# A change to a kernel

A Trainium2 kernel in Tile for eight cores. Each change is traced through the code before it is run; then its result is given, and at the end why.

## The inputs

From the reference program:

~~~python
D_MODEL = 1024
BATCH = 1
SEQ = 1024
DEPTH = 1
CHUNK = 64
N_META = 16
Q_BLOCK = 128
SB_HEADS = 8
SB_HEAD_DIM = 64
SB_WIDTH = SB_HEADS * SB_HEAD_DIM
SB_SCALE = SB_HEAD_DIM ** -0.5
HG_HEADS = 4
HG_KEY_DIM = 128
HG_VAL_DIM = 128
HG_KEY_WIDTH = HG_HEADS * HG_KEY_DIM
HG_VAL_WIDTH = HG_HEADS * HG_VAL_DIM
HG_SCALE = HG_KEY_DIM ** -0.5
N_BRANCH = 2
SPLIT_SIZES = (SB_WIDTH, SB_WIDTH, SB_WIDTH, SB_WIDTH,
               HG_KEY_WIDTH, HG_KEY_WIDTH, HG_VAL_WIDTH, HG_VAL_WIDTH,
               D_MODEL, D_MODEL)
IN_COLS = sum(SPLIT_SIZES)
EPS = 1e-6
kernel_name = "hybrid_stickbreak_hgrn2_block"
_drawn_inputs = setup_float32
def setup_float32(seed: int = 0) -> dict:
    key = jax.random.key(0)
    ks = jax.random.split(key, 10)
    f32 = jnp.float32
    x = jax.random.normal(ks[0], (BATCH, SEQ, D_MODEL), f32)
    meta = jax.random.normal(ks[1], (N_META, D_MODEL), f32)
    norm_g = 1.0 + 0.02 * jax.random.normal(ks[2], (DEPTH, D_MODEL), f32)
    w_in = jax.random.normal(ks[3], (DEPTH, D_MODEL, IN_COLS), f32) * D_MODEL ** -0.5
    w_sb_out = jax.random.normal(ks[4], (DEPTH, SB_WIDTH, D_MODEL), f32) * SB_WIDTH ** -0.5
    w_hg_out = jax.random.normal(ks[5], (DEPTH, HG_VAL_WIDTH, D_MODEL), f32) * HG_VAL_WIDTH ** -0.5
    w_out = jax.random.normal(ks[6], (DEPTH, D_MODEL, D_MODEL), f32) * D_MODEL ** -0.5
    hg_norm_g = 1.0 + 0.02 * jax.random.normal(ks[7], (DEPTH, HG_VAL_WIDTH), f32)
    hg_lb_logits = 0.1 * jax.random.normal(ks[8], (DEPTH + 1, HG_KEY_WIDTH), f32)
    final_norm_g = 1.0 + 0.02 * jax.random.normal(ks[9], (D_MODEL,), f32)
    return {"x": x, "meta": meta, "norm_g": norm_g, "w_in": w_in, "w_sb_out": w_sb_out,
            "w_hg_out": w_hg_out, "w_out": w_out, "hg_norm_g": hg_norm_g,
            "hg_lb_logits": hg_lb_logits, "final_norm_g": final_norm_g}
def setup_float32(seed=0):
    import zlib
    import numpy as np
    out = dict(_drawn_inputs(seed))
    spreads = {}
    factors = {'meta': 4.542,
     'norm_g': 5.076,
     'hg_norm_g': 8.0,
     'hg_lb_logits': 8.0,
     'final_norm_g': 2.851}
    for name, (base, spread) in spreads.items():
        noise = np.random.default_rng([zlib.crc32(name.encode()), seed]).standard_normal(out[name].shape)
        drawn = base * np.exp(spread * noise) if base else spread * noise
        out[name] = __import__('jax').numpy.asarray(drawn.astype(out[name].dtype))
    for name, factor in factors.items():
        out[name] = (out[name] * factor).astype(out[name].dtype)
    return out
def setup_inputs():
    return {k: jnp.asarray(v).astype(jnp.bfloat16) for k, v in setup_float32(0).items()}
~~~

## The kernel

This version passes the check below.

~~~python
from contextlib import ExitStack
import ml_dtypes
import numpy as np
import concourse.bass as bass
import concourse.tile as tile
from concourse import mybir
F32 = mybir.dt.float32
BF = mybir.dt.bfloat16
I32 = mybir.dt.int32
AF = mybir.ActivationFunctionType
OP = mybir.AluOpType
GROUPS = [list(range(8))]
EPS = 1e-6
NEG = -30000.0
LEVELS = (1, 2, 4, 8, 16)
def input_shard_spec():
    return {
        "hg_norm_g": (None, ("core_a", "core_b")),
        "hg_lb_logits": (None, ("core_a", "core_b")),
    }
def _const_block():
    p = np.arange(128)[:, None]
    c = np.arange(128)[None, :]
    ident = (p == c).astype(np.float32)
    negtri = -(p > c).astype(np.float32)
    negones = -np.ones((128, 128), np.float32)
    maskneg = np.where(p >= c, NEG, 0.0).astype(np.float32)
    q = p % 32
    t = np.arange(32)[None, :]
    ms = [(q == t)]
    for B in LEVELS:
        ms.append((q // (2 * B) == t // (2 * B)) & (q % (2 * B) < B) & (t % (2 * B) >= B))
    return np.concatenate([ident, -ident, negtri, negones, maskneg] + [m.astype(np.float32) for m in ms], axis=1)
def kernel(tc: tile.TileContext, ins: dict, outs: list) -> None:
    nc = tc.nc
    x, meta, w_in = ins["x"], ins["meta"], ins["w_in"]
    out = outs[0]
    consts_d = nc.inline_tensor(_const_block().astype(ml_dtypes.bfloat16), name="cblk")
    fl_np = np.zeros((8, 2), np.float32)
    fl_np[0::2, 0] = 1.0
    fl_np[1::2, 1] = 1.0
    flags_d = nc.inline_tensor(fl_np, name="cflags")
    pid = nc.sync.partition_id()
    hg, half = pid // 2, pid % 2
    with ExitStack() as es:
        es.enter_context(tc.manual_schedule(engines={mybir.EngineType.Activation, mybir.EngineType.PE, mybir.EngineType.DVE, mybir.EngineType.Pool}))
        pid_v = nc.vector.partition_id()
        half_v = pid_v % 2
        cp = es.enter_context(tc.sbuf_pool(name="cp", bufs=1))
        wp = es.enter_context(tc.sbuf_pool(name="wp", bufs=1))
        big = es.enter_context(tc.sbuf_pool(name="big", bufs=1))
        xp = es.enter_context(tc.sbuf_pool(name="xp", bufs=3))
        sm = es.enter_context(tc.sbuf_pool(name="sm", bufs=4))
        wk = es.enter_context(tc.sbuf_pool(name="wk", bufs=3))
        pp = es.enter_context(tc.psum_pool(name="pp", bufs=1))
        def mm_tile(name):
            return pp.tile([128, 512], F32, name=name, tag="mm", bufs=4)
        cst = cp.tile([128, 640 + 192], BF, name="cst")
        ident = cst[:, 0:128]
        negident = cst[:, 128:256]
        negtri = cst[:, 256:384]
        negones = cst[:, 384:512]
        maskneg = cst[:, 512:640]
        gT = cp.tile([128, 8], BF, name="gT")
        nc.gpsimd.dma_start(out=gT[:], in_=ins["norm_g"][0, :].rearrange("(k p) -> p k", p=128))
        def load_cols(dst, start, n):
            nc.sync.dma_start(out=dst, in_=w_in[0, :, bass.ds(start, n)].rearrange("(k p) c -> p k c", p=128))
        xt = [None] * 9
        def load_x(i):
            t = xp.tile([128, 1024], BF, name="xt", tag="xt", bufs=10)
            if i == 4:
                nc.sync.dma_start(out=t[0:16, :], in_=meta[:, :])
            else:
                o = half if i < 4 else 1 - half
                r = i if i < 4 else i - 5
                nc.sync.dma_start(out=t[:], in_=x[0, bass.ds(o * 512 + 128 * r, 128), :])
            xt[i] = t
        wf = wp.tile([128, 8, 128], BF, name="wf", tag="wf")
        wq = wp.tile([128, 8, 128], BF, name="wq", tag="wq")
        wig = wp.tile([128, 8, 256], BF, name="wig", tag="wig")
        wqk = wp.tile([128, 8, 128], BF, name="wqk", tag="wqk")
        wgv = wp.tile([128, 8, 128], BF, name="wgv", tag="wgv")
        load_x(0)
        load_x(1)
        nc.scalar.dma_start(out=cst[:], in_=consts_d[:, :])
        pid_a = nc.scalar.partition_id()
        half_a = pid_a % 2
        load_x(2)
        load_x(3)
        load_cols(wf[:], hg * 128 + 2560, 128)
        lbl = cp.tile([128, 2], BF, name="lbl")
        nc.sync.dma_start(out=lbl[:], in_=ins["hg_lb_logits"].rearrange("a k -> k a"))
        gv = cp.tile([128, 128], BF, name="gv")
        nc.sync.dma_start(out=gv[:], in_=ins["hg_norm_g"][0:1, :].broadcast_to([128, 128]))
        load_x(4)
        load_x(5)
        load_x(6)
        load_x(7)
        load_x(8)
        load_cols(wq[:], hg * 128 + 2048, 128)
        load_cols(wig[:, :, 0:128], hg * 128 + 3072, 128)
        load_cols(wig[:, :, 128:256], hg * 128 + 3584, 128)
        load_cols(wqk[:, :, 0:64], pid * 64, 64)
        load_cols(wqk[:, :, 64:128], pid * 64 + 512, 64)
        load_cols(wgv[:, :, 0:64], pid * 64 + 1536, 64)
        load_cols(wgv[:, :, 64:128], pid * 64 + 1024, 64)
        flg = cp.tile([128, 2], F32, name="flg")
        nc.sync.dma_start(out=flg[:], in_=flags_d[bass.ds(pid, 1), :].broadcast_to([128, 2]))
        wgs = []
        for k in range(4):
            wg = wp.tile([128, 8, 512], BF, name="wg", tag="wg", bufs=4)
            nc.sync.dma_start(out=wg[:], in_=w_in[0, :, 4096 + 512 * k:4608 + 512 * k].rearrange("(k p) c -> p k c", p=128))
            wgs.append(wg)
        wso = wp.tile([128, 4, 1024], BF, name="wso")
        nc.sync.dma_start(out=wso[:], in_=ins["w_sb_out"][0].rearrange("(r p) c -> p r c", p=128))
        who = wp.tile([128, 4, 1024], BF, name="who")
        nc.sync.dma_start(out=who[:], in_=ins["w_hg_out"][0].rearrange("(r p) c -> p r c", p=128))
        def rsqrt_newton(name, x, w):
            z = sm.tile([128, w], F32, name="z" + name, tag="z" + name, bufs=1)
            t = sm.tile([128, w], F32, name="t" + name, tag="t" + name, bufs=1)
            nc.vector.tensor_scalar(out=z[:].bitcast(I32), in0=x.bitcast(I32), scalar1=-0.5, scalar2=1597463007.0, op0=OP.mult, op1=OP.add)
            for k in range(2):
                nc.vector.scalar_tensor_tensor(out=t[:], in0=z[:], scalar=1.0 if k == 0 else 0.25, in1=z[:], op0=OP.mult, op1=OP.mult)
                nc.vector.tensor_tensor(out=t[:], in0=t[:], in1=x, op=OP.mult)
                nc.vector.scalar_tensor_tensor(out=z[:], in0=t[:], scalar=3.0, in1=z[:], op0=OP.subtract, op1=OP.mult)
            return z
        epst = cp.tile([128, 1], F32, name="epst")
        nc.vector.memset(epst[:], EPS)
        nc.scalar.preload_act_table_set("natural_log_exp_and_others")
        gfull = cp.tile([128, 8, 128], BF, name="gfull")
        nc.gpsimd.tensor_copy(out=gfull[:], in_=gT[:].unsqueeze(2).broadcast_to([128, 8, 128]))
        Sf = big.tile([128, 528], F32, name="Sf")
        nc.gpsimd.memset(Sf[:], 1.0)
        AT = big.tile([128, 4, 128], BF, name="AT")
        nc.gpsimd.memset(AT[:], 0.0)
        qb = {}
        kb = {}
        for B in (0,) + LEVELS + (32, 64):
            qb[B] = big.tile([128, 512], BF, name=f"qb{B}", tag=f"qb{B}")
            kb[B] = big.tile([128, 512], BF, name=f"kb{B}", tag=f"kb{B}")
            if B in LEVELS:
                nc.gpsimd.memset(qb[B][:], 0.0)
                nc.gpsimd.memset(kb[B][:], 0.0)
        lbd = cp.tile([128, 1], F32, name="lbd")
        nc.gpsimd.tensor_tensor(out=lbd[:], in0=lbl[:, 0:1], in1=lbl[:, 1:2], op=OP.subtract)
        uAB = big.tile([128, 16, 512], BF, name="uAB", tag="u16")
        uA, uB = uAB[:, 0:8, :], uAB[:, 8:16, :]
        uM = big.tile([128, 8, 16], BF, name="uM")
        rows = [16 if i == 4 else 128 for i in range(9)]
        xst, ptt = {}, {}
        ssb = sm.tile([128, 9], F32, name="ssb", tag="ssb", bufs=1)
        lnb = sm.tile([128, 9], F32, name="lnb", tag="lnb", bufs=1)
        rsb = sm.tile([128, 9], F32, name="rsb", tag="rsb", bufs=1)
        nc.vector.memset(ssb[:, 4:5], 1.0)
        def sumsq(i):
            n = rows[i]
            if i in (1, 7):
                junk = wk.tile([128, 1024], BF, name="junkv", tag="tmp", bufs=3)
                nc.vector.scalar_tensor_tensor(out=junk[0:n, :], in0=xt[i][0:n, :], scalar=1.0 / 1024, in1=xt[i][0:n, :], op0=OP.mult, op1=OP.mult, accum_out=ssb[0:n, i:i + 1])
            else:
                junk = wk.tile([128, 1024], BF, name="junk", tag="junk", bufs=1)
                nc.scalar.activation(out=junk[0:n, :], in_=xt[i][0:n, :], func=AF.Square, scale=1.0 / 32, accum_out=ssb[0:n, i:i + 1])
        def rstd(a, b):
            nc.scalar.activation(out=lnb[:, a:b], in_=ssb[:, a:b], func=AF.Ln, bias=epst[:])
            nc.scalar.activation(out=rsb[:, a:b], in_=lnb[:, a:b], func=AF.Exp, scale=-0.5)
        def scale(i):
            n = rows[i]
            xst[i] = xp.tile([128, 1024], BF, name="xs", tag="xs", bufs=3)
            nc.vector.tensor_scalar(out=xst[i][0:n, :], in0=xt[i][0:n, :], scalar1=rsb[0:n, i:i + 1], scalar2=None, op0=OP.mult)
        def transp(i):
            n = rows[i]
            ptt[i] = pp.tile([128, 8, 128], BF, name="ptr", tag="ptr", bufs=2)
            for k in range(8):
                nc.tensor.transpose(ptt[i][:, k, 0:n], xst[i][0:n, 128 * k:128 * k + 128], ident[0:n, 0:n])
        def evac(i):
            n = rows[i]
            if i == 4:
                dst = uM[:]
            elif i < 4:
                dst = uA[:, :, 128 * i:128 * i + 128]
            else:
                dst = uB[:, :, 128 * (i - 5):128 * (i - 4)]
            nc.vector.tensor_tensor(out=dst, in0=ptt[i][:, :, 0:n], in1=gfull[:, :, 0:n], op=OP.mult)
        warm = wk.tile([128, 512], BF, name="warm", tag="W", bufs=4)
        nc.vector.memset(warm[:], 0.0)
        pw = mm_tile("pw")
        def warm_up(k):
            for _ in range(k):
                nc.tensor.matmul(pw[:], warm[:, 0:128], warm[:], start=True, stop=True)
        warm_up(11)
        def proj(ps, w, u, n):
            for k in range(8):
                nc.tensor.matmul(ps, w[:, k, :], u[:, k, 0:n], start=(k == 0), stop=(k == 7))
        sumsq(0)
        rstd(0, 1)
        sumsq(2)
        sumsq(1)
        rstd(1, 3)
        scale(0)
        transp(0)
        warm_up(2)
        scale(1)
        transp(1)
        warm_up(2)
        evac(0)
        sumsq(3)
        rstd(3, 4)
        scale(2)
        transp(2)
        warm_up(2)
        evac(1)
        psf = mm_tile("psf")
        scale(3)
        proj(psf[:, 0:256], wf, uA, 256)
        transp(3)
        evac(2)
        sumsq(4)
        sumsq(5)
        sumsq(7)
        rstd(4, 6)
        scale(4)
        transp(4)
        evac(3)
        scale(5)
        for k in range(8):
            nc.tensor.matmul(psf[:, 256:512], wf[:, k, :], uA[:, k, 256:512], start=(k == 0), stop=(k == 7))
        evac(4)
        sumsq(6)
        sumsq(8)
        rstd(6, 9)
        thl = cp.tile([128, 1], F32, name="thl")
        nc.scalar.activation(out=thl[:], in_=lbd[:], func=AF.Tanh, scale=0.5)
        c0 = cp.tile([128, 1], F32, name="c0")
        nc.gpsimd.tensor_scalar(out=c0[:], in0=thl[:], scalar1=0.25, scalar2=0.75, op0=OP.mult, op1=OP.add)
        c1 = cp.tile([128, 1], F32, name="c1")
        nc.gpsimd.tensor_scalar(out=c1[:], in0=thl[:], scalar1=-0.25, scalar2=0.25, op0=OP.mult, op1=OP.add)
        nc1 = cp.tile([128, 1], F32, name="nc1")
        nc.gpsimd.tensor_scalar(out=nc1[:], in0=thl[:], scalar1=0.25, scalar2=-0.25, op0=OP.mult, op1=OP.add)
        gvs = cp.tile([128, 128], BF, name="gvs")
        nc.gpsimd.tensor_scalar(out=gvs[:], in0=gv[:], scalar1=0.5 ** 5 * 128.0 ** -0.5, scalar2=None, op0=OP.mult)
        sig = big.tile([128, 528], F32, name="sig", tag="sig")
        qf = big.tile([128, 512], F32, name="qf")
        transp(5)
        psm = mm_tile("psm")
        proj(psm[:, 0:16], wf, uM, 16)
        nc.scalar.activation(out=sig[:, 16:528], in_=psf[:], func=AF.Tanh, scale=0.5)
        nc.scalar.activation(out=sig[:, 0:16], in_=psm[:, 0:16], func=AF.Tanh, scale=0.5)
        psq = mm_tile("psq")
        proj(psq[:], wq, uA, 512)
        evac(5)
        scale(6)
        transp(6)
        scale(7)
        evac(6)
        scale(8)
        sq = wk.tile([128, 512], F32, name="sq", tag="tmp", bufs=3)
        nc.scalar.activation(out=sq[:], in_=psq[:], func=AF.Tanh, scale=0.5)
        f = big.tile([128, 528], F32, name="f")
        kk = big.tile([128, 528], F32, name="kk")
        nc.scalar.activation(out=kk[:], in_=sig[:], func=AF.Identity, scale=nc1[:], bias=c1[:])
        nc.vector.tensor_scalar(out=f[:], in0=sig[:], scalar1=c1[:], scalar2=c0[:], op0=OP.mult, op1=OP.add)
        nc.gpsimd.tensor_scalar(out=kk[:, 0:16], in0=kk[:, 0:16], scalar1=flg[:, 0:1], scalar2=None, op0=OP.mult)
        nc.vector.scalar_tensor_tensor(out=qf[:], in0=sq[:], scalar=1.0, in1=psq[:], op0=OP.add, op1=OP.mult)
        def level(B):
            a = 0 if B <= 8 else 16
            na = (528 - a) // (2 * B)
            def v(t, off):
                return t[:, off:].rearrange("p (n h b) -> p n h b", h=2, b=B)
            nc.gpsimd.tensor_tensor(out=v(qb[B], 0)[:, :, 1, :], in0=v(qf, 0)[:, :, 1, :], in1=v(f, 16)[:, :, 1, :], op=OP.mult)
            if B == 1:
                nc.vector.tensor_copy(out=v(kb[B], 0)[:, :, 0, :], in_=v(kk, 16)[:, :, 0, :])
            else:
                nc.vector.tensor_tensor(out=v(kb[B], 0)[:, :, 0, :], in0=v(kk, 16)[:, :, 0, :], in1=v(Sf, 16)[:, :, 0, :], op=OP.mult)
            Sv, Pv = v(Sf, a), v(f, a)
            sh = [128, na, B]
            if B == 1:
                nc.vector.tensor_copy(out=Sv[:, :, 0, :], in_=Pv[:, :, 1, :])
            else:
                nc.vector.tensor_tensor(out=Sv[:, :, 0, :], in0=Sv[:, :, 0, :], in1=Pv[:, :, 1, B - 1:B].broadcast_to(sh), op=OP.mult)
            nc.vector.tensor_tensor(out=Pv[:, :, 1, :], in0=Pv[:, :, 1, :], in1=Pv[:, :, 0, B - 1:B].broadcast_to(sh), op=OP.mult)
        inat = big.tile([128, 5, 128], BF, name="inat")
        gn = big.tile([128, 4, 128], BF, name="gn")
        sgvs = []
        def ig_pair(c2):
            ps = mm_tile("psi")
            for c in range(2):
                o = 256 * c2 + 128 * c
                for k in range(8):
                    nc.tensor.matmul(ps[:, 256 * c:256 * c + 256], uA[:, k, o:o + 128], wig[:, k, :], start=(k == 0), stop=(k == 7))
            pv = ps[:].rearrange("p (c w v) -> p c w v", c=2, w=2)
            sgg = wk.tile([128, 256], F32, name="sgg", tag="sgg", bufs=2)
            sgv = sgg[:].rearrange("p (c v) -> p c v", c=2)
            nc.scalar.activation(out=sgv, in_=pv[:, :, 1, :], func=AF.Tanh, scale=0.5)
            nc.scalar.activation(out=inat[:, 1 + 2 * c2:3 + 2 * c2, :], in_=pv[:, :, 0, :], func=AF.Copy)
            sgvs.append((sgv, pv))
        def ig_gate(c2):
            sgv, pv = sgvs[c2]
            nc.vector.scalar_tensor_tensor(out=sgv, in0=sgv, scalar=1.0, in1=pv[:, :, 1, :], op0=OP.add, op1=OP.mult)
        def ig_gn(c2):
            nc.gpsimd.tensor_tensor(out=gn[:, 2 * c2:2 * c2 + 2, :], in0=sgvs[c2][0], in1=gvs[:].unsqueeze(1).broadcast_to([128, 2, 128]), op=OP.mult)
        level(1)
        level(2)
        uO = big.tile([128, 8, 128], BF, name="uO")
        ig_pair(0)
        transp(7)
        ig_gate(0)
        level(4)
        evac(7)
        ig_pair(1)
        transp(8)
        psm = mm_tile("psm")
        for k in range(8):
            nc.tensor.matmul(psm[0:16, 0:128], uM[:, k, :], wig[:, k, 0:128], start=(k == 0), stop=(k == 7))
        nc.scalar.activation(out=inat[0:16, 0, :], in_=psm[0:16, 0:128], func=AF.Copy)
        ig_gate(1)
        evac(8)
        level(8)
        level(16)
        qT = big.tile([64, 1040], BF, name="qT")
        kT = big.tile([64, 1040], BF, name="kT")
        vT = big.tile([64, 1040], BF, name="vT", tag="vT")
        sgT = big.tile([64, 1040], BF, name="sgT")
        sgd = {}
        def sb_qk(u, fa):
            ps = mm_tile("ps")
            proj(ps[:], wqk, u, 512)
            nc.scalar.activation(out=qT[:, bass.ds(fa * 512 + 16, 512)], in_=ps[0:64, :], func=AF.Copy, scale=0.125)
            nc.scalar.activation(out=kT[:, bass.ds(fa * 512 + 16, 512)], in_=ps[64:128, :], func=AF.Copy)
        def sb_gv(u, fa, fv):
            ps = mm_tile("ps")
            proj(ps[:], wgv, u, 512)
            sgm = wk.tile([64, 512], F32, name="sgm", tag="tmp", bufs=3)
            nc.scalar.activation(out=sgm[:], in_=ps[0:64, :], func=AF.Tanh, scale=0.5)
            nc.scalar.activation(out=vT[:, bass.ds(fa * 512 + 16, 512)], in_=ps[64:128, :], func=AF.Copy, scale=0.25)
            return lambda: nc.vector.scalar_tensor_tensor(out=sgT[:, bass.ds(fv * 512 + 16, 512)], in0=sgm[:], scalar=1.0, in1=ps[0:64, :], op0=OP.add, op1=OP.mult)
        sb_qk(uA, half_a)
        level(32)
        fin = sb_gv(uA, half_a, half_v)
        level(64)
        kS = big.tile([128, 528], BF, name="kS")
        nc.vector.tensor_tensor(out=kS[:], in0=kk[:], in1=Sf[:], op=OP.mult)
        Pf = f
        fin()
        qP = big.tile([128, 512], BF, name="qP")
        nc.gpsimd.tensor_tensor(out=qP[:], in0=qf[:], in1=Pf[:, 16:528], op=OP.mult)
        nc.gpsimd.tensor_copy(out=qb[0][:], in_=qf[:])
        nc.gpsimd.tensor_copy(out=kb[0][:], in_=kk[:, 16:528])
        ig_gn(0)
        ig_gn(1)
        sb_qk(uB, 1 - half_a)
        def hg_tile(name):
            return pp.tile([128, 512], F32, name=name, tag="hg", bufs=1)
        fin = sb_gv(uB, 1 - half_a, 1 - half_v)
        nc.vector.tensor_copy(out=uO[:, :, bass.ds(half_v * 64, 64)], in_=uA[:, :, bass.ds(pid_v * 64, 64)])
        nc.vector.tensor_copy(out=uO[:, :, bass.ds(64 - half_v * 64, 64)], in_=uB[:, :, bass.ds(pid_v * 64, 64)])
        a2 = None
        def intra(b0, lv):
            nonlocal a2
            pa = hg_tile("pa") if b0 == 0 else pp.tile([128, 512], F32, name="pa2", tag="pav", bufs=1)
            for bi, B in enumerate(lv):
                for c in range(4):
                    for j in range(4):
                        o = 128 * c + 32 * j
                        nc.tensor.matmul(pa[32 * j:32 * j + 32, 128 * bi + 32 * c:128 * bi + 32 * c + 32], kb[B][:, o:o + 32], qb[B][:, o:o + 32], start=True, stop=True, tile_position=(0, 32 * j))
            nl = len(lv)
            am = wk.tile([128, 4, 4, 32], F32, name="am", tag="tmp", bufs=3)
            mk = cst[:, 640 + 32 * b0:640 + 32 * (b0 + nl)].rearrange("p (l t) -> p l t", t=32).unsqueeze(2).broadcast_to([128, nl, 4, 32])
            nc.vector.tensor_tensor(out=am[:, 0:nl, :, :], in0=pa[:, 0:128 * nl].rearrange("p (l c t) -> p l c t", l=nl, t=32), in1=mk, op=OP.mult)
            if b0 == 0:
                a2 = wk.tile([128, 2, 4, 32], F32, name="a2", tag="sgg", bufs=2)
                nc.gpsimd.tensor_tensor(out=a2[:], in0=am[:, 0:2, :, :], in1=am[:, 2:4, :, :], op=OP.add)
            else:
                nc.gpsimd.tensor_tensor(out=a2[:], in0=a2[:], in1=am[:, 0:2, :, :], op=OP.add)
        def intra_fin():
            for j in range(4):
                sl = slice(32 * j, 32 * j + 32)
                nc.gpsimd.tensor_tensor(out=AT[sl, :, sl], in0=a2[sl, 0, :, :], in1=a2[sl, 1, :, :], op=OP.add)
        def intra_big():
            pa = hg_tile("pa")
            for c in range(4):
                for j in (0, 2):
                    o = 128 * c + 32 * j
                    nc.tensor.matmul(pa[32 * j:32 * j + 32, 32 * c:32 * c + 32], kb[32][:, o:o + 32], qb[32][:, o + 32:o + 64], start=True, stop=True, tile_position=(0, 32 * j))
            for c in range(4):
                o = 128 * c
                nc.tensor.matmul(pa[0:64, 128 + 64 * c:192 + 64 * c], kb[64][:, o:o + 64], qb[64][:, o + 64:o + 128], start=True, stop=True)
            for j in (0, 2):
                nc.vector.tensor_copy(out=AT[32 * j:32 * j + 32, :, 32 * j + 32:32 * j + 64], in_=pa[32 * j:32 * j + 32, 0:128].rearrange("p (c t) -> p c t", t=32))
            nc.vector.tensor_copy(out=AT[0:64, :, 64:128], in_=pa[0:64, 128:384].rearrange("p (c t) -> p c t", t=64))
        LS = {}
        AC = {}
        slots = []
        spare = [(big, "sig"), (wp, "wf"), (wp, "wqk"), (wp, "wgv"), (wp, "wig"), (big, "vT"), (xp, "xs"), (xp, "xs"), (xp, "xs")]
        def half_slot():
            if not slots:
                if spare:
                    pool, tag = spare.pop()
                    pair = pool.tile([128, 1024], BF, name="S" + tag, tag=tag, bufs=3 if tag == "xs" else 1)
                else:
                    pair = xp.tile([128, 1024], BF, name="S", tag="xt", bufs=10)
                slots.extend([pair[:, 512:1024], pair[:, 0:512]])
            return slots.pop()
        Zp = {}
        def scores(g, j):
            t0 = max(16 + 512 * g, 128 * j)
            t1 = 528 + 512 * g
            n = 128 if j < 8 else 16
            ps = mm_tile("pz")
            d1 = min(t1, 128 * j + 128)
            diag = d1 > t0
            nc.tensor.matmul(ps[0:n, 0:t1 - t0], kT[:, 128 * j:128 * j + n], qT[:, t0:t1], start=True, stop=not diag)
            if diag:
                nc.tensor.matmul(ps[0:n, 0:d1 - t0], ident[0:n, 0:n], maskneg[0:n, t0 - 128 * j:d1 - 128 * j], start=False, stop=True)
            Zp[g, j] = (ps, diag, t0, t1 - t0, n)
        def soft(g, j):
            ps, diag, t0, w, n = Zp[g, j]
            S, L = half_slot(), half_slot()
            if g == 0 or diag:
                nc.scalar.activation(out=S[0:n, 0:w], in_=ps[0:n, 0:w], func=AF.Softplus)
                nc.scalar.activation(out=L[0:n, 0:w], in_=ps[0:n, 0:w], func=AF.Softplus, scale=-1.0)
            else:
                spf = wk.tile([128, 512], F32, name="spf", tag="tmp", bufs=3)
                nc.scalar.activation(out=spf[0:n, 0:w], in_=ps[0:n, 0:w], func=AF.Softplus)
                nc.vector.tensor_tensor(out=L[0:n, 0:w], in0=spf[0:n, 0:w], in1=ps[0:n, 0:w], op=OP.subtract)
                nc.gpsimd.tensor_copy(out=S[0:n, 0:w], in_=spf[0:n, 0:w])
            LS[g, j] = (S, L, t0, w, n)
        def accum(g, j):
            S1_, _, u0, uw, un = LS[g, j + 1]
            if (g, j + 1) in AC:
                a = half_slot()
                pa_, pu0, puw = AC[g, j + 1]
                if pu0 > u0:
                    nc.vector.tensor_copy(out=a[:, 0:pu0 - u0], in_=S1_[:, 0:pu0 - u0])
                nc.vector.tensor_tensor(out=a[:, pu0 - u0:uw], in0=S1_[:, pu0 - u0:uw], in1=pa_[:, 0:puw], op=OP.add)
                AC[g, j] = (a, u0, uw)
            elif un < 128:
                a = xp.tile([128, 16], BF, name=f"ac{g}_{j}", tag=f"ac{g}_{j}", bufs=1)
                nc.vector.memset(a[:], 0.0)
                nc.vector.tensor_copy(out=a[0:un, 0:uw], in_=S1_[0:un, 0:uw])
                AC[g, j] = (a, u0, uw)
            else:
                AC[g, j] = (S1_, u0, uw)
        kSn = big.tile([128, 5, 128], BF, name="kSn")
        ptr = pp.tile([128, 8, 128], BF, name="ptb", tag="hg", bufs=1)
        nc.tensor.transpose(ptr[0:16, 0, :], kS[:, 0:16], ident)
        for c in range(4):
            nc.tensor.transpose(ptr[:, 1 + c, :], kS[:, 16 + 128 * c:144 + 128 * c], ident)
        nc.vector.tensor_copy(out=kSn[0:16, 0, :], in_=ptr[0:16, 0, :])
        nc.vector.tensor_copy(out=kSn[:, 1:5, :], in_=ptr[:, 1:5, :])
        psm = mm_tile("psm")
        proj(psm[:, 0:16], wqk, uM, 16)
        proj(psm[:, 16:32], wgv, uM, 16)
        nc.scalar.activation(out=kT[:, 0:16], in_=psm[64:128, 0:16], func=AF.Copy)
        nc.scalar.activation(out=vT[:, 0:16], in_=psm[64:128, 16:32], func=AF.Copy, scale=0.25)
        for j in (3, 2, 1, 0):
            scores(1, j)
        fin()
        pS = hg_tile("pS")
        nc.tensor.matmul(pS[:, 0:128], kSn[0:16, 0, :], inat[0:16, 0, :], start=True, stop=True)
        S1 = big.tile([128, 128], F32, name="S1")
        nc.vector.tensor_copy(out=S1[:], in_=pS[:, 0:128])
        pD = pp.tile([128, 512], F32, name="pD", tag="pav", bufs=1)
        for c in range(4):
            nc.tensor.matmul(pD[:, 128 * c:128 * c + 128], kSn[:, 1 + c, :], inat[:, 1 + c, :], start=True, stop=True)
        D = big.tile([128, 512], F32, name="D")
        nc.vector.tensor_copy(out=D[:], in_=pD[:])
        vn = big.tile([128, 9, 64], BF, name="vn")
        ptv = pp.tile([128, 9, 64], BF, name="ptv", tag="hg", bufs=1)
        for j in range(9):
            n = 128 if j < 8 else 16
            nc.tensor.transpose(ptv[0:n, j, :], vT[:, 128 * j:128 * j + n], ident[0:64, 0:64])
        soft(1, 3)
        cur = S1
        send = big.tile([128, 128], BF, name="send")
        for c in range(4):
            last = 16 + 128 * c + 127
            nx = send if c == 3 else wk.tile([128, 128], F32, name="Sl", tag="Sl", bufs=2)
            nc.vector.scalar_tensor_tensor(out=nx[:], in0=cur[:], scalar=Pf[:, last:last + 1], in1=D[:, 128 * c:128 * c + 128], op0=OP.mult, op1=OP.add)
            cur = nx
            if c > 0:
                soft(1, 3 - c)
        nc.scalar.activation(out=vn[:, 0:8, :], in_=ptv[:, 0:8, :], func=AF.Copy)
        nc.scalar.activation(out=vn[0:16, 8, :], in_=ptv[0:16, 8, :], func=AF.Copy)
        wo = wp.tile([128, 8, 1024], BF, name="wo")
        srecv = big.tile([128, 8, 128], BF, name="srecv")
        with tc.collective(replica_groups=GROUPS, shared_outs=[srecv[:]], sems=1) as cc:
            (r,) = cc.sems
            inc = cc.remote_dma_broadcast_einops(srecv[:], send[:], remote_sem=r, repeat="R p f -> S p R f")
            cc.wait_inc(r, inc, acquire=[srecv[:]])
        nc.vector.tensor_copy(out=wo[:, 0, 0:1], in_=send[:, 0:1])
        nc.sync.dma_start(out=wo[:], in_=ins["w_out"][0].rearrange("(r p) c -> p r c", p=128))
        gfin = cp.tile([128, 1024], BF, name="gfin")
        nc.sync.dma_start(out=gfin[:], in_=ins["final_norm_g"][:].unsqueeze(0).broadcast_to([128, 1024]))
        xown = big.tile([128, 1024], BF, name="xown")
        for g in range(2):
            nc.sync.dma_start(out=xown[64 * g:64 * g + 64, :], in_=x[0, bass.ds(pid * 64 + 512 * g, 64), :])
        sgate = big.tile([128, 16, 128], BF, name="sgate")
        gate_ps = {}
        def gate_mm(c4, lo=0, hi=4):
            if lo == 0:
                gate_ps[c4] = pp.tile([128, 512], F32, name="gps", tag="ptr", bufs=2)
            for c in range(lo, hi):
                for k in range(8):
                    nc.tensor.matmul(gate_ps[c4][:, 128 * c:128 * c + 128], wgs[c4][:, k, 128 * c:128 * c + 128], uO[:, k, :], start=(k == 0), stop=(k == 7))
        def gate_act(c4):
            nc.scalar.activation(out=sgate[:, 4 * c4:4 * c4 + 4, :], in_=gate_ps[c4][:].rearrange("p (c t) -> p c t", t=128), func=AF.Tanh, scale=0.5)
        gate_mm(0)
        intra(0, (0, 1, 2, 4))
        intra(4, (8, 16))
        intra_fin()
        def score(g, j):
            scores(g, j)
            soft(g, j)
        Sc = []
        def hg_state():
            cur = big.tile([128, 128], F32, name="Sin")
            nc.vector.scalar_tensor_tensor(out=cur[:].unsqueeze(1), in0=srecv[:, bass.ds(pid_v // 2 * 2, 1), :], scalar=flg[:, 1:2], in1=S1[:].unsqueeze(1), op0=OP.mult, op1=OP.add)
            for c in range(4):
                sb_ = wk.tile([128, 128], BF, name="Sb", tag="Sb", bufs=4)
                nc.vector.tensor_copy(out=sb_[:], in_=cur[:])
                Sc.append(sb_)
                if c < 3:
                    last = 16 + 128 * c + 127
                    nx = wk.tile([128, 128], F32, name="Sl2", tag="Sl2", bufs=2)
                    nc.vector.scalar_tensor_tensor(out=nx[:], in0=cur[:], scalar=Pf[:, last:last + 1], in1=D[:, 128 * c:128 * c + 128], op0=OP.mult, op1=OP.add)
                    cur = nx
        def hg_out_mm():
            po = hg_tile("po")
            for c in range(4):
                nc.tensor.matmul(po[:, 128 * c:128 * c + 128], AT[:, c, :], inat[:, 1 + c, :], start=True, stop=False)
                nc.tensor.matmul(po[:, 128 * c:128 * c + 128], qP[:, 128 * c:128 * c + 128], Sc[c][:], start=False, stop=True)
            return po
        yhT = big.tile([128, 512], BF, name="yhT", tag="kb1")
        yh = big.tile([128, 4, 128], BF, name="yh", tag="qb1")
        hss = sm.tile([128, 4], F32, name="hss", tag="hss", bufs=1)
        def hg_square(po):
            for c in range(4):
                junk = wk.tile([128, 1024], BF, name="junk", tag="junk", bufs=1)
                nc.scalar.activation(out=junk[:, 0:128], in_=po[:, 128 * c:128 * c + 128], func=AF.Square, scale=0.5 / 128.0, accum_out=hss[:, c:c + 1])
        def hg_norm(po):
            nc.vector.tensor_scalar(out=hss[:], in0=hss[:], scalar1=EPS, scalar2=None, op0=OP.add)
            hsd = rsqrt_newton("h", hss[:], 4)
            for c in range(4):
                nc.vector.scalar_tensor_tensor(out=yh[:, c, :], in0=po[:, 128 * c:128 * c + 128], scalar=hsd[:, c:c + 1], in1=gn[:, c, :], op0=OP.mult, op1=OP.mult)
        def hg_transpose():
            ptr = pp.tile([128, 8, 128], BF, name="ptb", tag="hg", bufs=1)
            for c in range(4):
                nc.tensor.transpose(ptr[:, c, :], yh[:, c, :], ident)
            nc.vector.tensor_copy(out=yhT[:], in_=ptr[:, 0:4, :].rearrange("p c t -> p (c t)"))
        for j in (8, 7, 6, 5):
            score(1, j)
            accum(1, j - 1)
        intra_big()
        gate_mm(1, 0, 1)
        score(1, 4)
        accum(1, 3)
        hg_state()
        gate_mm(1, 1, 2)
        score(0, 4)
        accum(0, 3)
        accum(1, 2)
        score(0, 3)
        accum(0, 2)
        accum(1, 1)
        gate_mm(1, 2, 3)
        score(0, 2)
        accum(0, 1)
        accum(1, 0)
        po = hg_out_mm()
        gate_mm(1, 3, 4)
        score(0, 1)
        accum(0, 0)
        hg_square(po)
        score(0, 0)
        gate_act(0)
        hg_norm(po)
        ysT = wp.tile([64, 8, 2, 64], BF, name="ysT", tag="wq")
        Wt = {}
        def weights(g, j):
            S, L, t0, w, n = LS[g, j]
            pe = mm_tile("pe")
            nc.tensor.matmul(pe[0:n, 0:w], negident[0:n, 0:n], L[0:n, 0:w], start=True, stop=False)
            more = (g, j) in AC
            nc.tensor.matmul(pe[0:n, 0:w], negtri[0:n, 0:n], S[0:n, 0:w], start=False, stop=not more)
            if more:
                a, u0, uw = AC[g, j]
                nc.tensor.matmul(pe[0:n, u0 - t0:w], negones[:, 0:n], a[:, 0:uw], start=False, stop=True)
            Wt[g, j] = wk.tile([128, 512], BF, name="W", tag="W", bufs=4)
            nc.scalar.activation(out=Wt[g, j][0:n, 0:w], in_=pe[0:n, 0:w], func=AF.Exp)
        seq = [(1, j) for j in (4, 3, 2, 1, 0, 5, 6, 7, 8)] + [(0, j) for j in range(5)]
        pavs = {1: pp.tile([128, 512], F32, name="pav", tag="pav", bufs=1)}
        def av(i):
            g, j = seq[i]
            S, L, t0, w, n = LS[g, j]
            first = i == 0 or seq[i - 1][0] != g
            last = i + 1 == len(seq) or seq[i + 1][0] != g
            g0 = 16 + 512 * g
            if first and g == 0:
                pavs[0] = mm_tile("pav0")
            nc.tensor.matmul(pavs[g][0:64, t0 - g0:512], vn[0:n, j, :], Wt[g, j][0:n, 0:w], start=first, stop=last)
            if last:
                nc.vector.tensor_tensor(out=ysT[:, :, g, :], in0=pavs[g][0:64, :].rearrange("p (s t) -> p s t", t=64), in1=sgT[:, 16 + 512 * g:528 + 512 * g].rearrange("p (s t) -> p s t", t=64), op=OP.mult)
        for i in range(len(seq)):
            weights(*seq[i])
            if i == 1:
                gate_act(1)
            if i == 2:
                gate_mm(2)
                hg_transpose()
            if i == 4:
                gate_act(2)
            if i == 6:
                gate_mm(3)
            if i == 8:
                gate_act(3)
            if i >= 2:
                av(i - 2)
        av(len(seq) - 2)
        av(len(seq) - 1)
        nc.scalar.preload_act_table_set("natural_log_exp_and_others")
        yhr = big.tile([128, 8, 64], BF, name="yhr")
        ysr = big.tile([64, 8, 128], BF, name="ysr")
        with tc.collective(replica_groups=GROUPS, shared_outs=[yhr[:], ysr[:]], sems=2) as cc:
            r1, r2 = cc.sems
            i1 = cc.remote_dma_broadcast_einops(yhr[:], yhT[:].rearrange("p (s t) -> p s t", s=8), remote_sem=r1, rearrange="R p S t -> S p R t")
            i2 = cc.remote_dma_broadcast_einops(ysr[:], ysT[:].rearrange("p s g t -> p s (g t)"), remote_sem=r2, rearrange="R p S t -> S p R t")
            cc.wait_inc(r1, i1, acquire=[yhr[:]])
            cc.wait_inc(r2, i2, acquire=[ysr[:]])
        ys2 = big.tile([128, 4, 128], BF, name="ys2")
        ysv = ysr[:].rearrange("p (r two) t -> p r two t", two=2)
        nc.vector.tensor_copy(out=ys2[0:64, :, :], in_=ysv[:, :, 0, :])
        nc.vector.tensor_copy(out=ys2[64:128, :, :], in_=ysv[:, :, 1, :])
        mT = wp.tile([128, 8, 128], BF, name="mT", tag="wqk")
        t2s = []
        pfs = []
        for n2 in range(2):
            pf = pp.tile([128, 512], F32, name=f"pf{n2}", tag="ptr", bufs=2)
            nc.tensor.matmul(pf[:], ident, xown[:, 512 * n2:512 * n2 + 512], start=True, stop=False)
            pfs.append(pf)
        for c2 in range(2):
            p2 = mm_tile("p2")
            for c in range(4):
                ct = 4 * c2 + c
                for r in range(4):
                    nc.tensor.matmul(p2[:, 128 * c:128 * c + 128], who[:, r, 128 * ct:128 * ct + 128], yhr[:, 2 * r:2 * r + 2, :], start=(r == 0), stop=(r == 3))
            t2 = wk.tile([128, 512], BF, name="t2", tag="t2", bufs=2)
            nc.vector.scalar_tensor_tensor(out=t2[:], in0=sgate[:, 8 + 4 * c2:12 + 4 * c2, :].rearrange("p c t -> p (c t)"), scalar=1.0, in1=p2[:], op0=OP.add, op1=OP.mult)
            t2s.append(t2)
        for c2 in range(2):
            p1 = mm_tile("p1")
            for c in range(4):
                ct = 4 * c2 + c
                for r in range(4):
                    nc.tensor.matmul(p1[:, 128 * c:128 * c + 128], wso[:, r, 128 * ct:128 * ct + 128], ys2[:, r, :], start=(r == 0), stop=(r == 3))
            t1 = wk.tile([128, 512], BF, name="t1", tag="t1", bufs=1)
            nc.vector.scalar_tensor_tensor(out=t1[:], in0=sgate[:, 4 * c2:4 * c2 + 4, :].rearrange("p c t -> p (c t)"), scalar=1.0, in1=p1[:], op0=OP.add, op1=OP.mult)
            nc.vector.tensor_tensor(out=mT[:, 4 * c2:4 * c2 + 4, :].rearrange("p c t -> p (c t)"), in0=t1[:], in1=t2s[c2][:], op=OP.add)
        for c2 in range(2):
            for n2 in range(2):
                for ct in range(4 * c2, 4 * c2 + 4):
                    nc.tensor.matmul(pfs[n2][:], mT[:, ct, :], wo[:, ct, 512 * n2:512 * n2 + 512], start=False, stop=(ct == 7))
        fss = sm.tile([128, 2], F32, name="fss", tag="fss", bufs=1)
        hg_ = wp.tile([128, 1024], F32, name="hf", tag="wig")
        for n2 in range(2):
            sl = slice(512 * n2, 512 * n2 + 512)
            junk = wk.tile([128, 1024], BF, name="junk", tag="junk", bufs=1)
            nc.scalar.activation(out=junk[:, 0:512], in_=pfs[n2][:], func=AF.Square, scale=1.0 / 32, accum_out=fss[:, n2:n2 + 1])
            nc.vector.tensor_tensor(out=hg_[:, sl], in0=pfs[n2][:], in1=gfin[:, sl], op=OP.mult)
        fv = sm.tile([128, 1], F32, name="fv", tag="fv", bufs=1)
        nc.gpsimd.tensor_tensor(out=fv[:], in0=fss[:, 0:1], in1=epst[:], op=OP.add)
        fln = sm.tile([128, 1], F32, name="fln", tag="fln", bufs=1)
        nc.scalar.activation(out=fln[:], in_=fss[:, 1:2], func=AF.Ln, bias=fv[:])
        fsd = sm.tile([128, 1], F32, name="fsd", tag="fsd", bufs=1)
        nc.scalar.activation(out=fsd[:], in_=fln[:], func=AF.Exp, scale=-0.5)
        ob = wp.tile([128, 1024], BF, name="ob", tag="wgv")
        nc.vector.tensor_scalar(out=ob[:, 0:512], in0=hg_[:, 0:512], scalar1=fsd[:], scalar2=None, op0=OP.mult)
        nc.scalar.activation(out=ob[:, 512:1024], in_=hg_[:, 512:1024], func=AF.Copy, scale=fsd[:])
        every = big.tile([128, 8, 1024], BF, name="every", tag="u16")
        with tc.collective(replica_groups=GROUPS, shared_outs=[every[:]], sems=1) as cc:
            (r,) = cc.sems
            inc = cc.remote_dma_broadcast_einops(every[:], ob[:], remote_sem=r, repeat="R p c -> S p R c")
            cc.wait_inc(r, inc, acquire=[every[:]])
        for g in range(2):
            nc.sync.dma_start(
                out=out[0, 512 * g:512 * g + 512, :].rearrange("(r t) c -> t r c", t=64),
                in_=every[64 * g:64 * g + 64, :, :],
            )
~~~

## The check

Each version is built for the chip and then run in the instruction-level simulator with its race detector on. The run must end, and the outputs must be finite and agree with the reference within bounds. A version can fail by a data race, a semaphore race, a deadlock, NaN or inf, wrong values, a read of memory that it has not written, or a refusal by the build. The simulator fills memory that was never written with NaN and refuses most reads of bytes that still belong to an earlier tile. Tile gives a tile its slot at its first write; tiles of one tag take their slots in the order in which the code first writes them, while other ready work may be reordered; a deadlock over slots is found when the kernel is built.

## Change 1, to the kernel above

~~~diff
--- before.py
+++ after.py
@@ -4,6 +4,7 @@
 import concourse.bass as bass
 import concourse.tile as tile
 from concourse import mybir
+from concourse.replica_groups import get_cc_xor_peer_info
 F32 = mybir.dt.float32
 BF = mybir.dt.bfloat16
 I32 = mybir.dt.int32
@@ -676,12 +677,25 @@
         nc.vector.tensor_scalar(out=ob[:, 0:512], in0=hg_[:, 0:512], scalar1=fsd[:], scalar2=None, op0=OP.mult)
         nc.scalar.activation(out=ob[:, 512:1024], in_=hg_[:, 512:1024], func=AF.Copy, scale=fsd[:])
         every = big.tile([128, 8, 1024], BF, name="every", tag="u16")
-        with tc.collective(replica_groups=GROUPS, shared_outs=[every[:]], sems=1) as cc:
-            (r,) = cc.sems
-            inc = cc.remote_dma_broadcast_einops(every[:], ob[:], remote_sem=r, repeat="R p c -> S p R c")
-            cc.wait_inc(r, inc, acquire=[every[:]])
+        with tc.collective(replica_groups=GROUPS, shared_outs=[every[:]], sems=2) as cc:
+            sems = list(cc.sems)
+            for arm in tc.SwitchCoreId([mybir.EngineType.Pool], n=128):
+                rank = arm.logical % 8
+                if rank == 0:
+                    cc.wait_entry_barrier(synchronizes=[every[:]])
+                for h in range(2):
+                    cs = slice(512 * h, 512 * h + 512)
+                    if rank == 0:
+                        total = sum(get_cc_xor_peer_info(arm.logical + q, q, node_id_4=arm.node_id_4).peer_dma_mask.bit_count() for q in range(1, 8))
+                        cc.wait_inc(sems[h], total, acquire=[every[:]])
+                    else:
+                        to = get_cc_xor_peer_info(arm.logical, rank, node_id_4=arm.node_id_4)
+                        cc.remote_dma(every[:, rank, cs], ob[:, cs], remote_sem=sems[h], pid=to.peer_pid, routing_id=to.peer_routing_id, dma_engine_mask=to.peer_dma_mask)
         for g in range(2):
-            nc.sync.dma_start(
-                out=out[0, 512 * g:512 * g + 512, :].rearrange("(r t) c -> t r c", t=64),
-                in_=every[64 * g:64 * g + 64, :, :],
-            )
+            gs = slice(64 * g, 64 * g + 64)
+            nc.sync.dma_start(out=out[0, 512 * g:512 * g + 64, :], in_=ob[gs, :])
+        for h in range(2):
+            cs = slice(512 * h, 512 * h + 512)
+            for g in range(2):
+                gs = slice(64 * g, 64 * g + 64)
+                nc.sync.dma_start(out=out[0, 512 * g + 64:512 * g + 512, cs].rearrange("(r t) c -> t r c", t=64), in_=every[gs, 1:8, cs])
~~~

### Trace

1. Hunks in order.
   - The import adds `get_cc_xor_peer_info`, a name used only at build time.
   - The last collective goes from one semaphore to two. The broadcast becomes per-core arms on Pool, with rank 0 waiting and ranks 1 to 7 sending halves of `ob` into `every[:, rank, cs]`.
   - The output stage changes from two DMAs out of `every[64g:64g+64, :, :]` to two DMAs out of `ob` (rows 0 to 63 of each 512-row group) and four out of `every[gs, 1:8, cs]`. Tag `u16`, shape [128, 8, 1024] and the PSUM banks are unchanged.

2. Peer arithmetic. The sender calls `get_cc_xor_peer_info(arm.logical, rank, ...)`. With logical 1, 1 xor 1 = 0; with logical 4, 4 xor 4 = 0; with logical 7, 7 xor 7 = 0. Each of the seven senders therefore targets the rank 0 core of its group of eight, as `rank = arm.logical % 8` and the function's name imply. Slots 1 to 7 are disjoint, and each sender writes two disjoint column halves, 0:512 and 512:1024. No two writes overlap at the receiver.

3. Counts. Does the total on rank 0 match what arrives? The wait sums `get_cc_xor_peer_info(arm.logical + q, q, ...).peer_dma_mask.bit_count()` for q = 1..7. For q = 3 that is the call with logical 3, xor 3, which is exactly the call whose mask core 3 passes as `dma_engine_mask=to.peer_dma_mask`. If one increment arrives per engine in the mask, the sum is the full count. The body of `remote_dma` is not printed, so this unit is not shown. Semaphore h counts only half h, so a later half cannot fill an earlier wait. The Trainium skill's DMA page warns about two in-flight transfers sharing a semaphore; here seven transfers share one, but the wait is for the full sum, which no subset can reach.

4. Entry barrier. Only `if rank == 0: cc.wait_entry_barrier(synchronizes=[every[:]])` is explicit. Can a sender write into core 0's `every` while core 0 still reads `uAB`, the earlier holder of `u16`? The last readers of `uAB` on a core are the projections and the two `uO` copies. A core's `yhT` and `ysT` follow in its data flow: `ysT` needs `vn`, `sgT` and the softmax weights, and DVE issues its `ysT` product after the `uO` copies. A sender's `ob` needs `yhr` and `ysr` from every core, core 0 included, through `cc.wait_inc(r2, i2, acquire=[ysr[:]])`. So core 0's `uAB` reads precede any sender's `ob` by data flow. Whether `remote_dma` itself waits for the barrier is not printed. This does not stand as a definite race.

5. Source readiness. `ob[:, 0:512]` comes from DVE and `ob[:, 512:1024]` from ScalarE. The sends name `ob[:, cs]` as their input, so Tile's dependency tracking covers both producers. The `ob` DMAs on the sync queue only read, so they do not conflict with the remote reads. `ob` reuses `wgv`, whose last readers lie far earlier; that line is unchanged.

6. Output geometry on core 0. For g = 0, `out[0, 0:64, :]` takes `ob[0:64, :]`, token rows 0 to 63, which are core 0's own. `out[0, 64:512, cs]` is viewed as t r c with shape [64, 7, 512], and `every[0:64, 1:8, cs]` is [64, 7, 512]. Slot index 0 of that view is rank 1, and rank 1's tokens start at row 64. For g = 1, rows 512 to 575 come from `ob[64:128]` and the rest from slots 1:8. All 1024 rows are covered once. The partition dimension is dim 0 of the SBUF operand, so the addressing is legal. On core 0 the result is right.

7. Output on core 3. These DMAs stand outside the `for arm in tc.SwitchCoreId(...)` loop, so every core issues them. `out[0, 0:64, :]` receives core 3's `ob[0:64, :]`, although its tokens are rows 192 to 255 by `x[0, bass.ds(pid * 64 + 512 * g, 64), :]`. Then `every[0:64, 1:8, 0:512]` is read. Who wrote those bytes on core 3? All sends go to rank 0, the arm for rank 3 contains no receive, and the kernel has no local write into `every`. Before the change `remote_dma_broadcast_einops(every[:], ob[:], ...)` filled all eight slots on every core, and each core waited with `acquire=[every[:]]`. Both are gone on ranks 1 to 7.

8. What those bytes are. `every` is [128, 8, 1024] BF, 16 KiB per partition, and shares tag `u16` with `uAB`, [128, 16, 512] BF, also 16 KiB. On cores 1 to 7, slots 1:8 physically still hold normalised transposed activations from `evac`. The read is thus of another tile's bytes, which the check's simulator refuses; if it were let through, the values would be finite but wrong. The same happens on cores 1, 2 and 4 to 7.

9. Could this not count? It would not if only core 0's `out` and reads mattered. The printed text does not say which cores' outputs are compared, and the passing code filled `out` fully on all eight. The stale read, however, happens on seven cores whatever the comparison covers.

10. Remaining places. Six output DMAs replace two on the sync queue, with disjoint destinations. Core 0's read of half h follows the `wait_inc` that acquires `every`. Two semaphores are a small demand. Shapes and dtypes match, and no cast is made.

11. Weighing. The arithmetic on core 0 holds. The certain fault is that cores 1 to 7 read `every[gs, 1:8, cs]`, which no one writes there and whose slot still holds `uAB`. The forecast is a refused read of another tile's data, with wrong values next in rank; a pass remains possible if only core 0 is judged and the collective's claim on `every` satisfies the read check elsewhere.

Verdict before the run: it reads memory that it has not written, or goes out of bounds (chance of passing: 40 in 100).

### Result

The version read memory that it had not written, or went out of bounds.

~~~text
concourse.bass_interp.WorkerFailure: Worker process crashed during simulation: 2 (exit code 1), 3 (exit code 1), 4 (exit code 1), 5 (exit code 1), 6 (exit code 1), 8 (exit code 1)
Worker 2 raised RuntimeError: Attempt to read data for sbuf tensor every_1311 (id: 187) accessed memory that's potentially conflicting with
- uAB_213 (line 147, id: 52)
(The other workers' errors are in this exception's `raised`, and on stderr.)
~~~

## Why change 1 failed

Another version passed the same check. Against the failing version:

~~~diff
--- before.py
+++ after.py
@@ -575,6 +575,8 @@
         score(0, 0)
         gate_act(0)
         hg_norm(po)
+        every = big.tile([128, 8, 1024], BF, name="every", tag="u16")
+        nc.gpsimd.memset(every[:].bitcast(F32), 0.0)
         ysT = wp.tile([64, 8, 2, 64], BF, name="ysT", tag="wq")
         Wt = {}
         def weights(g, j):
@@ -676,7 +678,6 @@
         ob = wp.tile([128, 1024], BF, name="ob", tag="wgv")
         nc.vector.tensor_scalar(out=ob[:, 0:512], in0=hg_[:, 0:512], scalar1=fsd[:], scalar2=None, op0=OP.mult)
         nc.scalar.activation(out=ob[:, 512:1024], in_=hg_[:, 512:1024], func=AF.Copy, scale=fsd[:])
-        every = big.tile([128, 8, 1024], BF, name="every", tag="u16")
         with tc.collective(replica_groups=GROUPS, shared_outs=[every[:]], sems=2) as cc:
             sems = list(cc.sems)
             for arm in tc.SwitchCoreId([mybir.EngineType.Pool], n=128):
~~~

Only the rank 0 arm announces and acquires `every`, and every send targets rank 0: `cc.remote_dma(every[:, rank, cs], ob[:, cs], ...)`. On ranks 1 to 7 nothing writes `every`, locally or remotely. Yet the four output DMAs reading `every[gs, 1:8, cs]` stand after the arm loop, so all eight cores issue them. There the slot of tag `u16` still holds `uAB`, 16 KiB per partition like `every`; the message names exactly that pair on worker 2.

The deciding rule is the check's: most reads of bytes still belonging to an earlier tile are refused, these output DMAs' reads among them. In the kernel that passes, the broadcast `repeat="R p c -> S p R c"` filled all eight slots on every core.

Both hunks of the repair matter: the tile is created earlier and `nc.gpsimd.memset(every[:].bitcast(F32), 0.0)` writes all of it on every core, after the last `uAB` readers. That gives ranks 1 to 7 defined bytes, but zeros, and their `ob` rows still go to rows 0 to 63 and 512 to 575. It silences the check; the seven cores' `out` remains wrong, and the pass suggests that the comparison is likely satisfied by core 0.

The refusal is the simulator's; going by the code alone, a chip would store stale activations in the rows of those seven outputs that come from `every`, as useless as the zeros. Core 0's output is unaffected by this fault.

The trace in hindsight. The forecast was right. Step 7 decided it, by asking who writes `every` on core 3; step 8 named the earlier tile correctly, and the message confirms it.

Its sizes hold: 8 × 1024 × 2 and 16 × 512 × 2 bytes are both 16 KiB. Step 2's peers, 4 xor 4 = 0 and the like, hold.

Step 3's unit per engine and step 4's barrier inside `remote_dma` rested on unprinted lines; this result settles neither, though the other version passed with the same sends and counts. Step 9's doubt is settled for the read: it is refused on other cores. Step 7's wrong rows on cores 1 to 7 remain in the passing version, so the check tolerates them. One clause of step 7 is false: on ranks 1 to 7 the fill of `every` is gone, but the acquire is not. The output DMAs that read `every` stand after the arms join, so on every core they wait for the largest count that any arm announced, and the join makes up the missing counts on the other arms. On ranks 1 to 7 that wait is met although no byte has arrived. Step 1's "rank 0 waiting" is loose as well: `cc.wait_inc` here holds no engine itself, and later accesses of `every` wait for the count. Neither slip changes the forecast.

To carry over. When a broadcast to all cores becomes sends to one core, check each later read of the receive buffer that still runs on every core: who writes those bytes on the cores that receive nothing, and which earlier tile of the same tag held them.
